# A change to a kernel

A Trainium2 kernel in raw Bass. Each change is traced through the code before it is run; then its result is given, and at the end why.

## The inputs

From the reference program:

~~~python
D_MODEL = 1024
BATCH = 1
SEQ = 512
DEPTH = 2
HEAD_DIM = 64
ROPE_DIM = HEAD_DIM // 4
ROPE_THETA = 500000.0
Q_BLOCK = 128
LN_EPS = 1e-5
DIFF_HEADS = 4
NSA_HEADS = 8
NSA_KV_HEADS = 2
NSA_CMP_LEN = 32
NSA_CMP_STRIDE = 16
NSA_CMP_HIDDEN = 256
NSA_SEL_LEN = 64
NSA_TOPK = 8
NSA_WINDOW = 512
NSA_Q_BLOCK = 64
NSA_N_BRANCH = 3
NSA_BIG = 1e4
NEG = -1e30
FOX_HEADS = D_MODEL // HEAD_DIM
FOX_WIDTH = FOX_HEADS * HEAD_DIM
D_FF = 4 * D_MODEL
ALPHA = (2 * DEPTH) ** 0.25
BETA = (8 * DEPTH) ** -0.25
N_EVEN = (DEPTH + 1) // 2
N_ODD = DEPTH // 2
DIFF_QK = DIFF_HEADS * 2 * HEAD_DIM
DIFF_V = DIFF_HEADS * 2 * HEAD_DIM
NSA_Q = NSA_HEADS * HEAD_DIM
NSA_KV = NSA_KV_HEADS * HEAD_DIM
EVEN_SPLITS = (DIFF_QK, DIFF_QK, DIFF_V, NSA_Q, NSA_KV, NSA_KV, NSA_KV, NSA_KV, NSA_KV, NSA_KV, NSA_HEADS * NSA_N_BRANCH)
EVEN_COLS = sum(EVEN_SPLITS)
EVEN_MIX = DIFF_V + NSA_Q
ODD_SPLITS = (FOX_WIDTH, FOX_WIDTH, FOX_WIDTH, FOX_HEADS)
ODD_COLS = sum(ODD_SPLITS)
DEPTH_2 = 1
def setup_inputs(seed=0):
    out = dict(first_inputs(seed))
    for name, value in second_inputs(seed + 1).items():
        if name != "x":
            out[name + "_2"] = value
    return out
def setup_inputs(seed=0):
    import zlib
    import numpy as np
    out = dict(_drawn_inputs(seed))
    spreads = {}
    factors = {'diff_subln': 23.651,
     'nsa_pe': 30.325,
     'nsa_cmp_b1': 56.516,
     'ctx_2': 8.0,
     'c_ctx_2': 8.0,
     'b_ada_2': 4.245,
     'ssd_conv_b_2': 8.0,
     'ssd_dt_bias_2': 3.251,
     'ssd_d_2': 35.161,
     'ssd_norm_w_2': 4.602,
     'pool_scale_2': 8.0,
     'ln1_b_2': 2.776,
     'ffn_conv_b_2': 8.0,
     'ln2_b_2': 2.852,
     'nsa_cmp_w1': 2.95}
    for name, (base, spread) in spreads.items():
        noise = np.random.default_rng([zlib.crc32(name.encode()), seed]).standard_normal(out[name].shape)
        drawn = base * np.exp(spread * noise) if base else spread * noise
        out[name] = __import__('jax').numpy.asarray(drawn.astype(out[name].dtype))
    for name, factor in factors.items():
        out[name] = (out[name] * factor).astype(out[name].dtype)
    return out
~~~

## The kernel

This version passes the check below. Parts that the changes do not touch are left out, as marked.

~~~python
import math
from contextlib import ExitStack
import numpy as np
import concourse.bass as bass
from concourse import mybir
F32 = mybir.dt.float32
F32R = mybir.dt.float32r
ALU = mybir.AluOpType
ACT = mybir.ActivationFunctionType
AX = mybir.AxisListType
P = 128
D = 1024
S = 512
TT = S // P
KT = D // P
HD = 64
# ... lines 17 to 21 left out
N_CMP = 31
# ... lines 23 to 33 left out
def shape_constants():
# ... lines 35 to 47 left out
    cmp_end = np.arange(N_CMP) * 16 + 31
# ... lines 49 to 64 left out
    parts = [("cos", cos), ("sin", sin), ("ident", np.eye(P)), ("swap", swap), ("causal", causal),
# ... lines 66 to 68 left out
    at, where = 0, {}
# ... lines 70 to 92 left out
class Stages:
    def __init__(self):
        self.total, self.base, self.before, self.own = {}, {}, {}, {}
    def add(self, stage, **counts):
        self.before[stage] = dict(self.total)
# ... lines 98 to 105 left out
def build(nc, A, out, debug=None):
# ... lines 107 to 151 left out
    SPLIT0, TILE0, at, tiles_at = {}, {}, 0, 0
    for stage, n, n_tiles in (("proj0", 24, 6), ("out0", 8, 6), ("mlp0", 64, 3), ("proj1", 28, 6), ("out1", 8, 6), ("mlp1", 64, 3), ("w_in", 20, 3), ("out2", 8, 6),
                              ("ffn2", 88, 2)):
        SPLIT0[stage], TILE0[stage] = at, tiles_at
        at, tiles_at = at + n, tiles_at + n_tiles
    FORGET = 1
    CONSTS = 2 * 16
    SMALL_INPUTS = 4 * 16
    GROUPS0 = ([("T", (0, 512), (("V", t, 0, 512), 1.0)) for t in range(TT)]
               + [("F", (m * P, m * P + P), (None, 1.0)) for m in range(4)]
               + [("F", (m * P, m * P + P), (None, -0.125)) for m in range(4)] * 2
               + [("F", (m * P, m * P + P), (("K", 4 + m) if m < 2 else None, 1.0)) for m in range(4)]
# ... lines 164 to 170 stand in the diff
        def sb(name, shape):
            return ctx.enter_context(nc.sbuf_tensor(name + "_sb", shape, F32))
        def pb(name):
            return ctx.enter_context(nc.psum_tensor(name, [P, 512], F32))
        def sem(name):
            return ctx.enter_context(nc.semaphore(name))
        X = sb("X", [P, TT, D])
        with ExitStack() as overlay:
            Hh, Hl, Wh, Wl, XTh, XTl, _, KSr, tabr = (overlay.enter_context(nc.sbuf_tensor(name, shape, F32R)) for name, shape in (
                ("hidden_high", [P, 16, S]), ("hidden_low", [P, 16, S]), ("weights_high", [P, 4, 1024]),
                ("weights_low", [P, 4, 1024]), ("xt_high", [P, KT, S]), ("xt_low", [P, KT, S]), ("under_raw", [P, KT, S]),
                ("staged_even", [P, 4, S]), ("table_rounded", [P, A["table"].shape[1]])))
        wide = sb("wide", [P, 32, S])
        SC = sb("SC", [P, 2, TT, S])
        PT = sb("PT", [P, TT, S])
        qb = sb("qb", [P, 2, S])
        kb = sb("kb", [P, 2, S])
        XT = sb("XT", [P, KT, S])
        ring = sb("ring", [P, 2, 4096])
        KS4 = sb("KS4", [P, 4, S])
        table = sb("table", [P, A["table"].shape[1]])
        raw = ring[:, 1, :].rearrange("p (s q n) -> p s q n", s=2, q=2)
        QT, KTT = wide[:, 0:8, :], wide[:, 8:16, :]
        x_raw = wide[:, 0:8, :]
        V = wide[:, 16:24, :].rearrange("p (t h) n -> p t (h n)", t=TT)
        O = wide[:, 24:32, :].rearrange("p (t h) n -> p t (h n)", t=TT)
        cols = sb("cols", [P, A["cols"].shape[1]])
        rows = sb("rows", [P, 2, D])
        stat = sb("stat", [P, TT, 2, 6])
        agg = sb("agg", [P, TT, 2])
        rstd = sb("rstd", [P, 4, TT])
        mnp, smp, rsp = (sb(name, [P, 2, TT, 2]) for name in ("mnp", "smp", "rsp"))
        og = sb("og", [P, TT, P])
        lamrow = og[:, 0:2, :].rearrange("p a (b n) -> p a b n", b=2)
        lam = sb("lam", [P, 8])
        gate = sb("gate", [P, TT, 24])
        w2 = sb("w2", [P, 2, 2, P])
        scratch = wide[:, 26:28, :].rearrange("p a b -> p (a b)")
        hc = scratch[:, 0:248].rearrange("p (a b) -> p a b", a=4)
        hc2 = scratch[:, 256:512].rearrange("p (a g n) -> p a g n", a=4, g=2)
        kcc = sb("kcc", [P, 2, 62])
        vcc = sb("vcc", [HD, P])
        crow = rows[0:16, :, :].rearrange("p a (b n) -> p (a b) n", n=S)
        ones = sb("ones", [P, P])
        cols2 = sb("cols2", [P, A["cols2"].shape[1]])
        modc = sb("modc", [P, 64])
        csil = sb("csil", [P, 2, 2, KT])
        bd = sb("bd", [P, 2, 256])
        poolw = sb("poolw", [P, 2, P])
        tks = sb("tks", [P, 160])
        ncs = sb("ncs", [P, TT, 16])
        ecs = sb("ecs", [P, TT, 16])
        nega = sb("nega", [16, 4])
        drow = sb("drow", [P, 8])
        ys = sb("ys", [P, 3, TT, 2])
        pcm = sb("pcm", [P, 2, 32])
# ... lines 227 to 233 stand in the diff
        G = [pb(f"G{i}") for i in range(4)]
        TR = [pb(f"TR{i}") for i in range(2)]
        OB = [pb(f"OB{i}") for i in range(2)]
        def tab(name, n=P):
            a, b = where[name]
            return table[0:n, a:b]
        act_buf = [tab("cos"), tab("sin")]
        ogf = og[:, :, :].rearrange("p a b -> p (a b)")
        ident = tab("ident")
        BANKS = [G, [TR[0], TR[1], OB[1], OB[0]]]
        FED = [TR, OB, G[0:2], G[2:4]]
# ... lines 245 to 253 left out
        act_out = sem("psum_emptied_by_scalar")
# ... lines 255 to 275 left out
        s_smalla = sem("scalar_small_steps")
# ... lines 277 to 344 left out
        def columns(stage, n):
            return slice(0, 8) if n >= {"proj1": 25, "w_in": 17}.get(stage, 1 << 30) else slice(0, 1024)
        def high_split(act, stage, n, i=0, first=False):
# ... lines 348 to 355 left out
            nc.scalar.activation(Wh[:, n % 4, c], raw_quarter(Q)[:, c], ACT.Copy).then_inc(w_hi, 1)
# ... lines 357 to 361 left out
        def turn_bank(t, h, stage=None):
            return G[2 * t + h] if stage == "x5" and t < 2 else (TR, OB)[t % 2][h]
# ... lines 364 to 373 left out
        C2 = dict(bada=16, dt_bias=80, a_log=81, fwd=82, bwd=83, conv=84, conv_b=108, norm=116, pool=120, ffn=122)
        def col(name, n=0, rows_=P):
            return cols2[0:rows_, C2[name] + n:C2[name] + n + 1]
        def tiles(a, b):
            return wide[:, a:b, :].rearrange("p a b -> p (a b)")
        xbcT, Z, Btok = wide[:, 0:8, :], wide[:, 11:15, :], wide[:, 15, :]
        CX = tiles(8, 11).rearrange("p (a b) -> p a b", b=CTX)
        STATE = wide[:, 8:10, :]
        CT = KS4[:, :, :].rearrange("p a (b n) -> p (a b) n", n=CTX)
        CTh, CTl = (Hl[:, a:a + 4, :].rearrange("p a (b n) -> p (a b) n", n=CTX) for a in (0, 4))
        fnetT, CXT = wide[:, 16:18, :], wide[:, 18:20, :]
        ctok = KS4[:, :, :].rearrange("p (t a) n -> p t (a n)", t=2)
        XW = wide[:, 20:24, :]
        Hn = O
        Hn1 = wide[:, 0:8, :].rearrange("p (t h) n -> p t (h n)", t=TT)
        XS, Y, FAB = wide[:, 24:28, :], wide[:, 28:32, :], wide[:, 28:32, :]
        XF, XB = wide[:, 0:4, :], wide[:, 16:20, :]
        MB = [PT, wide[:, 20:24, :]]
        def modulated(stage, t, h):
            return KS4[:, 2 * (t % 2) + h, :] if stage == "x4" else wide[:, 2 * t + h, :]
# ... lines 394 to 402 left out
        CR = rows[0:16, :, :].rearrange("p a b -> p (a b)")
# ... lines 404 to 406 left out
        def main_bank(n):
            return G[2 + n] if n < 2 else (TR + OB)[(n - 2) % 4]
# ... lines 409 to 411 left out
        SUMS = [wide[:, 15 + 16 * (m // 2), :] if m % 2 == 0 else KS4[:, m // 2, :] for m in range(4)]
        HALF = [x[:, :, :].rearrange("p a (b n) -> p (a b) n", b=2) for x in (Hh, Hl)]
        def up_bank(k):
            return (TR + OB)[k - 4] if 4 <= k < 8 else G[k % 4]
# ... lines 416 to 441 left out
        def fox_tensor(pe):
            def scores(n, t):
# ... lines 444 to 450 left out
                T_ = slice(t * P, (t + 1) * P)
                for i, (a, b) in enumerate(((x[:, 0, T_], x[:, 2, :]), (x[:, 0, T_], x[:, 3, :]), (x[:, 1, T_], x[:, 2, :]),
                                            (forget_ones, c))):
                    for e in range(2):
                        r = slice(e * HD, (e + 1) * HD)
# ... lines 456 to 460 left out
            def turn(n, k):
# ... lines 462 to 468 left out
                for x, e in enumerate(es):
                    for b in range(t + 1):
                        at = (x * (t + 1) + b) * P
                        mm = nc.tensor.transpose(TR[k % 2][:, at:at + P], pair_scores(n, e, t)[:, b * P:(b + 1) * P], ident)
                mm.then_inc(pair_turned, 1)
            def attended(n):
# ... lines 475 to 479 left out
                for b in range(TT):
                    for e in range(2):
                        c = (2 * n + e) * HD
                        mm = nc.tensor.matmul(OB[n % 2][e * HD:(e + 1) * HD, b * P:S], lhsT=V[:, b, c:c + HD], rhs=PTU[:, e, b, b * P:S],
# ... lines 484 to 501 left out
        def stage_high(act, n):
# ... lines 503 to 506 left out
            for x, src in ((0, QT), (2, KTT)):
                nc.scalar.activation(staged(n)[:, x, :], src[:, n, :], ACT.Copy).then_inc(staged_hi, 1)
        def fox_scalar(act):
            def exp(n, t):
                if n >= N_FOX:
                    return
                for e in range(2):
                    act.wait_ge(pair_least, 8 * n + 2 * t + e + 1)
                    p = pair_scores(n, e, t)
                    nc.scalar.activation(p, p, ACT.Exp, scale=-1.0, bias=mnp[:, n % 2, t, e:e + 1],
                                         accum_out=smp[:, n % 2, t, e:e + 1]).then_inc(pair_exp, 1)
            def scale(n):
                act.wait_ge(pair_rec, 4 * n + 4)
                for e in range(2):
                    p = pair_scores(n, e, 3)
                    nc.scalar.activation(p, p, ACT.Copy, scale=rsp[:, n % 2, 3, e:e + 1]).then_inc(pair_scaled_act, 1)
            def mixed_high(n):
# ... lines 524 to 526 left out
                nc.scalar.activation(mixed(n)[0], OB[n % 2][:, :], ACT.Copy).then_inc(mix_hi, 1)
# ... lines 528 to 540 left out
        def fox_vector(dve):
# ... lines 542 to 562 left out
            def mixed_low(n):
# ... lines 564 to 567 left out
                nc.vector.tensor_tensor(out=lo, in0=OB[n % 2][:, :], in1=hi, op=ALU.subtract).then_inc(mix_lo, 1)
# ... lines 569 to 615 left out
        def fox_rows(sp):
            sp.wait_ge(s_small, SMALL["fox"])
# ... lines 618 to 628 left out
        CMP_SLAB = [X[:, :, :].rearrange("p t n -> p (t n)"), ring[:, 1, :]]
# ... lines 630 to 659 left out
        def spread_bank(i):
            return OB[(i + 1) % 2]
        def even_bank(n):
            return OB[0 if n < N_DIFF else slot_of(n)[0] % 2]
        def even_tensor(pe, between):
# ... lines 665 to 680 left out
            def turn(n, k):
# ... lines 682 to 685 left out
                if t == "cmp":
                    pe.wait_ge(s_small, SMALL["pcmp"])
# ... lines 688 to 738 left out
            def spread(i):
                pe.wait_ge(even_roots, 1)
                if i == 0:
                    pe.wait_ge(s_small, SMALL["pcmp"])
# ... lines 743 to 779 left out
        def even_high(act, items):
            for j in items:
# ... lines 782 to 784 left out
                nc.scalar.activation(buf[:, at, :], src, ACT.Copy).then_inc(even_staged_hi, 1)
        def even_scalar(act, between):
# ... lines 787 to 794 left out
            def scale(n):
                act.wait_ge(even_rec, inverts_until(n, 2))
                for e in range(2):
                    p = pair_scores(n, e, 3)
                    nc.scalar.activation(p, p, ACT.Copy, scale=rsp[:, n % 2, 3, e:e + 1]).then_inc(even_scaled_act, 1)
            def use(n):
# ... lines 801 to 803 left out
                if n < N_DIFF:
                    nc.scalar.activation(wide[:, n, :], even_bank(n)[:, :], ACT.Copy).then_inc(even_used, 1)
# ... lines 806 to 808 left out
                elif slot_of(n)[1]:
                    nc.scalar.activation(mixed(4 + slot_of(n)[0])[0], even_bank(n)[:, :], ACT.Copy).then_inc(even_mix_hi, 1)
            def normed_high(i):
                act.wait_ge(even_normed, i + 1)
                nc.scalar.activation(mixed(i)[0], wide[:, 8 + i, :], ACT.Copy).then_inc(even_normed_hi, 1)
# ... lines 814 to 837 left out
        def even_vector(dve, between):
# ... lines 839 to 877 left out
            def copy(n, k):
# ... lines 879 to 881 left out
                if t == "cmp":
                    nc.vector.tensor_copy(wide[0:HD, 28 + es, :], TR[at % 2][0:HD, :]).then_inc(even_copied, 1)
# ... lines 884 to 896 left out
            def mixed_low(i):
                dve.wait_ge(even_mix_hi, i + 1)
                hi, lo = mixed(4 + i)
                nc.vector.tensor_tensor(out=lo, in0=OB[i % 2][:, :], in1=hi, op=ALU.subtract).then_inc(even_mix_lo, 1)
# ... lines 901 to 952 left out
        def even_gpsimd(gp):
# ... lines 954 to 966 left out
            def normed_low(i):
                gp.wait_ge(even_normed_hi, i + 1)
                hi, lo = mixed(i)
                tt(out=lo, in0=wide[:, 8 + i, :], in1=hi, op=ALU.subtract).then_inc(even_normed_lo, 1)
# ... lines 971 to 1141 left out
        def tensor_second(pe, stage_start, slab_wait, token_slab, token_slab_by_tile, normalized, first_quarters):
# ... lines 1143 to 1166 left out
            for n in range(2):
                main_product(n, slice(2 * P, S)).then_inc(quarters, 1)
# ... lines 1169 to 1341 left out
        def scalar_second(act, normalize):
            ac = nc.scalar.activation
            def modulated_high(stage, t, halves=(0, 1)):
                base = st(stage, "tr")
                scale0, shift0 = (8, 0) if stage == "x4" else (32, 24)
                for h in halves:
# ... lines 1348 to 1353 left out
                    for b in range(4):
                        f, c = 4 * h + b, slice(b * P, (b + 1) * P)
                        ac(y[:, c], turn_bank(t, h, stage)[:, c], ACT.Identity, scale=modc[:, scale0 + f:scale0 + f + 1],
                           bias=modc[:, shift0 + f:shift0 + f + 1]).then_inc(x_val, 1)
                    act.wait_ge(x_val, 4 * (X_HIGH[stage] - X_HIGH["x4"] + high_place(stage, t, h)))
                    ac(XTh[:, 4 * h:4 * h + 4, t * P:(t + 1) * P], y.rearrange("p (b c) -> p b c", b=4),
                       ACT.Copy).then_inc(xt_hi, 1)
# ... lines 1361 to 1527 left out
            def centre(m):
# ... lines 1529 to 1532 left out
                ac(SUMS[m % 4], up_bank(m)[:, :], ACT.Identity, scale=cols2[:, f + 4:f + 5], bias=cols2[:, f + 9:f + 10]).then_inc(act_out, 1)
            def gelu(p):
# ... lines 1535 to 1538 left out
            def high_hidden(p):
                if 0 <= p < 22:
# ... lines 1541 to 1543 left out
                    ac(hidden_both(HALF[0], p), SUMS[2 * (p % 2)].rearrange("p (a n) -> p a n", a=2), ACT.Copy).then_inc(hid_hi, 1)
# ... lines 1545 to 1563 left out
        def vector_second(dve, down_wait, layer_norm, first_half):
# ... lines 1565 to 1724 left out
            for b in range(4):
                dve.wait_ge(s_twoa, A2.of(f"ym{b}"))
                V2.do(f"yml{b}", stt(out=XTl[:, b, :], in0=(TR + OB)[b][:, :], scalar=col("norm", b), in1=XTh[:, b, :],
# ... lines 1728 to 1739 left out
            def modulated_second(t):
                dve.wait_ge(tr_ready, st("x5", "tr") + 2 * t + 2)
                y = modulated("x5", t, 1)
                for b in range(4):
                    f, c = 4 + b, slice(b * P, (b + 1) * P)
# ... lines 1745 to 1755 left out
            for m in range(0, 44, 2):
                for x, tap in enumerate((0, 1, 2, 3, 5, 6, 7, 8)):
                    for e in range(2):
                        if x == 0:
                            dve.wait_ge(act_out, a0 + m + e + 1)
# ... lines 1761 to 1763 left out
                        to = [slice(max(0, -d), n - max(0, d)) for d, n in ((dr, 8), (dc, GRID_W))]
                        of = [slice(max(0, d), n - max(0, -d)) for d, n in ((dr, 8), (dc, GRID_W))]
# ... lines 1766 to 1786 left out
        def _(sp):
# ... lines 1788 to 1810 left out
            sp.dma_start(cols[:, :], A["cols"]).then_inc(s_const, 16)
            sp.dma_start(X[:, :, :].rearrange("p t n -> p (t n)"), A["slabs"][0]).then_inc(slab_in[0], 16)
            def rope_partners(r):
                g = ROPED0[r][0]
                sp.wait_ge(act_out, st("proj0", "act") + g + 1)
# ... lines 1816 to 1819 left out
                for a in (0, 8, HD, HD + 8):
                    b = a + 8 if a % HD == 0 else a - 8
                    sp.dma_start(wide[b:b + 8, 30 + r % 2, :], wide[a:a + 8, 24 + r % 2, :]).then_inc(rope_moved[r % 2], 16)
            def shifted_copies():
                sp.wait_ge(act_out, st("proj0", "act") + 18)
# ... lines 1825 to 1846 left out
            sp.wait_ge(act_out, st("proj0", "act") + 24)
# ... lines 1848 to 1870 left out
        def _(gp):
            nc.gpsimd.memset(wide[:, 30:32, :], 0.0).then_inc(rope_zeroed, 1)
# ... lines 1873 to 1877 left out
            def gain_bias(n, gain, bias):
                if n:
                    gp.wait_ge(ln_dve, LN_PLACE[NORMS[n - 1], "bi", TT - 1])
                gp.dma_start(rows[:, 0, :], gain.partition_broadcast(P)).then_inc(gb_in, 16)
                gp.dma_start(rows[:, 1, :], bias.partition_broadcast(P)).then_inc(gb_in, 16)
            gp.wait_ge(s_const, CONSTS)
            for r, (g, *_) in enumerate(ROPED0):
                gp.wait_ge(act_out, st("proj0", "act") + g + 1)
                if r >= 2:
                    gp.wait_ge(rope_dve, 2 * (r - 2) + 2)
                nc.gpsimd.tensor_tensor(out=wide[:, 26 + r % 2, :], in0=wide[:, 24 + r % 2, :], in1=tab("cos"),
# ... lines 1889 to 1929 left out
        def _(pe):
            def slab_wait(s, pairs=0):
                pe.wait_ge(slab_in[s % 2], pairs * 16 + 16 * (s // 2 + 1))
            def stage_start(stage):
                a = st.before[stage].get("act", 0)
                v = st.before[stage].get("dve", 0)
                if a:
                    pe.wait_ge(act_out, a)
                if v:
                    pe.wait_ge(dve_out, v)
            def turn(stage, src, t):
                base = st(stage, "tr")
                for h in range(2):
# ... lines 1943 to 1946 left out
                    for b in range(4):
                        c = (4 * h + b) * P
                        mm = nc.tensor.transpose(turn_bank(t, h, stage)[:, b * P:(b + 1) * P], src[:, t, c:c + P], ident)
# ... lines 1950 to 1957 left out
            def first_quarters(before, tr_stage, stage, first_tile, outs):
                for t in range(first_tile, 2):
                    normalized(before, tr_stage, t)
                pe.wait_ge(act_out, st.before[stage]["act"])
                pe.wait_ge(tr_out, st(tr_stage, "tr") + 4)
                for c in (slice(0, 2 * P), slice(2 * P, S)):
# ... lines 1964 to 1981 left out
            def token_slab(stage, n0, banks, ready, width=512, between={}, feat=turned, unused=0, by_pairs=False):
                for p in range(4):
# ... lines 1984 to 1988 left out
                    for t, k in pairs:
                        if p == 0 and k == 0:
                            ready(t)
                        T_ = slice(t * P, (t + 1) * P)
# ... lines 1993 to 2001 left out
            def token_slab_by_tile(stage, n0, banks, feat, after, more=False):
                for t in range(TT):
                    T_ = slice(t * P, (t + 1) * P)
# ... lines 2005 to 2024 left out
            def ada_sums(part, j):
                pe.wait_ge(ada_steps, j * 8 + (32 * part + 8))
                for q in range(4):
                    mm = nc.tensor.matmul(OB[0][:, q:q + 1], lhsT=ogf[:, q * P:(q + 1) * P], rhs=ones[:, 0:1], start=True, stop=True)
                mm.then_inc(ada_cols, 1)
            def turn_context():
                pe.wait_ge(ln_norm, st("ln_ctx", "norm") + 2)
                pe.wait_ge(act_out, st("mlp1", "act") + 32)
                for b in range(KT):
                    for t in range(2):
                        mm = nc.tensor.transpose(G[b // 2][:, (b % 2) * CTX + t * P:(b % 2) * CTX + (t + 1) * P], ctok[:, t, b * P:(b + 1) * P], ident)
                    if b % 2:
                        mm.then_inc(tr_ready, 1)
            def mlp_products(stage, ada, after):
                Q, a, v, h = SPLIT0[stage], st(stage, "act"), st(stage, "dve"), st(stage, "hidden")
                for part, (up, down) in enumerate(PARTS[stage]):
                    if part:
                        pe.wait_ge(dve_out, v + 4)
                    def four(i, sum_behind=None, last_sum=True):
                        for m in range(4):
                            pe.wait_ge(w_lo, i * 4 + (Q + m + 1))
                            pe.wait_ge(act_out, i * 4 + (a + m - 3))
# ... lines 2047 to 2063 left out
                    for j in range(down - 4 * part):
# ... lines 2065 to 2069 left out
                        if j == (8 if part else 1):
                            pe.wait_ge(act_out, a)
# ... lines 2072 to 2076 left out
                        for k in range(2):
                            n = 2 * pair + k
                            pe.wait_ge(hidden, h + n + 1)
                            for t in range(TT):
                                T_ = slice(t * P, (t + 1) * P)
# ... lines 2082 to 2090 left out
            def bank_ready(g):
                if g >= 4:
                    pe.wait_ge(act_out, g - 3)
            def first_turned(k):
                pe.wait_ge(xt0_lo, k + 1)
                return turned(k)
            pe.wait_ge(rope_zeroed, 1)
            for _ in range(5):
                nc.tensor.matmul(OB[0][:, :], lhsT=wide[:, 30, 0:P], rhs=wide[:, 31, :], start=True, stop=True)
            for g in range(24):
                if GROUPS0[g][0] == "F":
                    bank_ready(g)
                    feature_tile("proj0", g, G[g % 4][:, :]).then_inc(quarters, 1)
                elif g % 4 == 0:
                    token_slab("proj0", g, G, lambda t: bank_ready(g + t), GROUPS0[g][1][1], feat=turned if g else first_turned)
# ... lines 2106 to 2123 stand in the diff
                pe.wait_ge(s_small_in, SMALL_INPUTS)
                for h in range(2):
                    nc.tensor.matmul(CB[:, 0:HD], lhsT=w2[:, 0, h, :], rhs=hc2[:, h, :, :].rearrange("p g n -> p (g n)"), start=(h == 0), stop=(h == 1))
                for h in range(2):
                    mm = nc.tensor.matmul(CB[0:HD, HD:P], lhsT=hc2[:, 2 + h, :, :].rearrange("p g n -> p (g n)"), rhs=w2[:, 1, h, 0:HD],
                                          start=(h == 0), stop=(h == 1))
                mm.then_inc(s_smallp, 1)
            def cmp_swap():
                pe.wait_ge(s_small, SMALL["kraw"])
                nc.tensor.matmul(CB[:, P:P + 62], lhsT=tab("swap"), rhs=kcc[:, 0, :], start=True, stop=True).then_inc(s_smallp, 1)
            def cmp_scores(x):
                pe.wait_ge(s_small, SMALL["krope"] + 2 * x)
                for i in range(2):
                    for t in range(TT):
                        c = i * 256 + t * HD
                        mm = nc.tensor.matmul(CB[:, c:c + 2 * N_CMP], lhsT=QT[:, 4 + 2 * x + i, t * P:(t + 1) * P],
# ... lines 2140 to 2154 left out
            for g in range(3, 16):
                pe.wait_ge(act_out, a0 + g - 2)
                feature_tile("proj1", FORGET + g, G[(g + 1) % 4][:, :]).then_inc(quarters, 1)
            for g in (16, 20):
                token_slab("proj1", FORGET + g, [G[(t + 1) % 4] for t in range(TT)], lambda t: pe.wait_ge(act_out, a0 + g + t - 2),
                           unused=3 if g == 20 else 0)
            pe.wait_ge(act_out, a0 + 25)
# ... lines 2162 to 2169 left out
        def _(act):
            def normalize(stage, src=X, dst=X, then=None, deferred=False):
# ... lines 2172 to 2174 left out
                def apply(t, dst, mark=""):
                    act.wait_ge(ln_dve, LN_PLACE[stage, "nm" + mark, t])
                    nc.scalar.activation(dst[:, t, :], src[:, t, :], ACT.Identity, scale=rstd[:, 2, t:t + 1],
                                         bias=rstd[:, 3, t:t + 1]).then_inc(ln_norm, 1)
# ... lines 2179 to 2188 left out
            def split_copy(stage, t):
                base = st(stage, "tr")
                for h in range(2):
                    act.wait_ge(tr_ready, base + 2 * t + h + 1)
                    nc.scalar.activation(XTh[:, 4 * h:4 * h + 4, t * P:(t + 1) * P], turn_bank(t, h)[:, :].rearrange("p (b c) -> p b c", b=4),
                                         ACT.Copy).then_inc(xt_hi, 1)
# ... lines 2195 to 2214 left out
            def modulate_context():
                act.wait_ge(s_two, V2.of("mod3"))
                act.wait_ge(tr_ready, st("x_ctx", "tr") + 4)
                for b in range(KT):
                    m = nc.scalar.activation(CT[:, b, :], G[b // 2][:, (b % 2) * CTX:(b % 2 + 1) * CTX], ACT.Identity,
                                             scale=modc[:, 56 + b:57 + b], bias=modc[:, 48 + b:49 + b])
                    if b % 2:
                        m.then_inc(tr_out, 1)
            def relu(stage, hooks={}):
                n, u = 0, 0
                q, a, h = st(stage, "quarters"), st(stage, "act"), st(stage, "hidden")
                def four(i, first=False):
                    for m in range(4):
# ... lines 2228 to 2232 left out
                        nc.scalar.activation(act_buf[m % 2], G[m][:, :], ACT.Relu).then_inc(act_out, 1)
                        act.wait_ge(act_out, i * 4 + (a + u + m + 1))
# ... lines 2235 to 2249 left out
            for n in range(4):
                act.wait_ge(xt_in[n], 16)
                for k in (2 * n, 2 * n + 1):
                    nc.scalar.activation(XTh[:, k, :], x_raw[:, k, :], ACT.Copy).then_inc(xt0_hi, 1)
# ... lines 2254 to 2256 left out
            for g in range(24):
# ... lines 2258 to 2261 left out
                if g == 8:
                    act.wait_ge(s_const, CONSTS)
                    act.wait_ge(s_small, SMALL["lam"])
                    nc.scalar.activation(lam[:, 2:4], lam[:, 0:2], ACT.Exp).then_inc(s_smalla, 1)
                if g == 20:
                    act.wait_ge(rope_dve, 2 * 5)
                    act.wait_ge(s_small, SMALL["windows"] + 2)
# ... lines 2269 to 2273 left out
                if dst is None:
# ... lines 2275 to 2277 left out
                    dst_ap, r = wide[:, 24 + r % 2, :], r + 1
                else:
                    dst_ap = KTT[:, dst[1], :] if dst[0] == "K" else V[:, dst[1], dst[2]:dst[3]]
                nc.scalar.activation(dst_ap, G[g % 4][:, 0:dst_ap.free_size()], ACT.Copy, scale=scale).then_inc(act_out, 1)
            act.wait_ge(act_out, 24)
            nc.scalar.activation(gate[:, :, :], V[:, :, 768:792], ACT.Exp, scale=-1.0).then_inc(s_smalla, 1)
            nc.scalar.activation(csil[:, 0, :, :].rearrange("p a k -> p (a k)"), cols2[:, 0:16], ACT.Exp, scale=-1.0).then_inc(s_smalla, 1)
            act.wait_ge(quarters, 24)
            act.wait_ge(rope_dve, 2 * len(ROPED0))
# ... lines 2287 to 2297 stand in the diff
            def cmp_exp():
                act.wait_ge(s_small, SMALL["scmp"])
                pcv = PC.rearrange("p i t g n -> p (i t g) n")[:, :, 0:N_CMP]
                nc.scalar.activation(pcv, pcv, ACT.Exp, scale=-1.0).then_inc(s_smalla, 1)
            even_scalar(act, {(1, 0): cmp_hidden_out, (1, 1): cmp_bias, (2, 0): cmp_tanh, (5, 0): cmp_exp})
            out_splits("out0", 2)
            norm_to_products("out0", "x1", "mlp0", True)
            relu("mlp0")
            norm_to_products("mlp0", "x2", "proj1", True)
            q0 = st("proj1", "quarters")
            act.wait_ge(quarters, q0 + FORGET)
            nc.scalar.activation(crow[:, 0, :], G[0][0:16, :], ACT.Identity, bias=cols[0:16, 4:5]).then_inc(act_out, 1)
            for g in range(24):
# ... lines 2311 to 2323 left out
                nc.scalar.activation(o, G[(g + 1) % 4][:, :], ACT.Copy, scale=sc_).then_inc(act_out, 1)
                if g == 0:
                    act.wait_ge(s_small, SMALL["fabs"])
                    nc.scalar.activation(crow[:, 2, :], crow[:, 1, :], ACT.Exp, scale=-1.0).then_inc(s_smalla, 1)
                elif g == 1:
                    act.wait_ge(s_smalla, SMALLA["fexp"])
                    nc.scalar.activation(crow[:, 1, :], crow[:, 2, :], ACT.Ln, bias=1.0).then_inc(s_smalla, 1)
                if g == 17:
                    act.wait_ge(act_out, st("proj1", "act") + 10)
                    stage_high(act, 0)
            act.wait_ge(quarters, q0 + 28)
            act.wait_ge(act_out, st("proj1", "act") + 25)
# ... lines 2336 to 2342 left out
        def _(dve):
            small = [0]
            def step(ins, wait=True):
                small[0] += 1
                ins.then_inc(s_small, 1)
                if wait:
                    dve.wait_ge(s_small, small[0])
            def mark(name, add=0):
                assert SMALL[name] == small[0] + add, (name, SMALL[name], small[0] + add)
# ... lines 2352 to 2381 left out
            def ada_move(part, j, less=0):
                dve.wait_ge(ada_cols, j + (4 * part + 1 - less))
                at = 48 + 4 * part if isinstance(j, int) and j - less == 3 else j * 4 + (12 * part - 4 * less)
                dst, bias = ((x[:, bass.ds(at + o, 4)] if not isinstance(at, int) else x[:, at + o:at + o + 4]) for x, o in ((modc, 0), (cols2, 16)))
                nc.vector.tensor_tensor(out=dst, in0=OB[0][:, 0:4], in1=bias, op=ALU.add).then_inc(ada_moved, 1)
# ... lines 2387 to 2408 left out
            def mlp(stage, alpha, ada, hooks={}):
                n, u = 0, 0
                q, h = st(stage, "quarters"), st(stage, "hidden")
                def four(part, i):
                    if not (isinstance(i, int) and (i == 0 or n == 0 and i < 3)):
                        ada_move(part, i, 1)
                    for m in range(4):
# ... lines 2416 to 2425 left out
                        at = bass.ds(i * 4 + m, 1) if not isinstance(i, int) else slice(4 * i + m, 4 * i + m + 1)
# ... lines 2427 to 2468 left out
            def layer_norm(stage, eps, src=X, residual_of=None, eps_then=None, hooks={}):
# ... lines 2470 to 2472 left out
                for op, t in LN_ORDER[stage][TT if started else 0:]:
# ... lines 2474 to 2502 left out
                    elif op == "ga":
# ... lines 2504 to 2507 left out
                        ins = nc.vector.scalar_tensor_tensor(out=X[:, t, :], in0=X[:, t, :], scalar=agg[:, t, 0:1], in1=rows[:, 0, :],
                                                             op0=ALU.subtract, op1=ALU.mult)
                    else:
                        own("ga", t)
                        dve.wait_ge(ln_std, scalar_place(stage, "root", t, ""))
                        ins = nc.vector.scalar_tensor_tensor(out=X[:, t, :], in0=X[:, t, :], scalar=r[:, 2, :], in1=rows[:, 1, :],
                                                             op0=ALU.mult, op1=ALU.add)
                    ins.then_inc(ln_dve, 1)
            for n in range(4):
                for k in (2 * n, 2 * n + 1):
                    dve.wait_ge(xt0_hi, k + 1)
                    nc.vector.tensor_tensor(out=XTl[:, k, :], in0=x_raw[:, k, :], in1=XTh[:, k, :], op=ALU.subtract).then_inc(xt0_lo, 1)
                if n < 3:
                    low_splits("proj0", range(n, n + 1))
# ... lines 2522 to 2532 stand in the diff
            step(nc.vector.tensor_tensor(out=lamrow[:, :, 0, :], in0=lamrow[:, :, 0, :], in1=lamrow[:, :, 1, :], op=ALU.mult))
            step(nc.vector.tensor_reduce(lam[:, 0:2], lamrow[:, :, 0, :], AX.X, ALU.add))
            mark("lam")
            step(nc.vector.tensor_scalar(cols[:, 37:38], cols[:, 37:38], 1.0 - LAM_INIT, None, ALU.mult))
            n = 9
            for r, (g, *dst) in enumerate(ROPED0):
                which, idx = dst
                if g == 18:
                    low_splits("proj0", range(n, 21))
                    n = 21
                    windows()
# ... lines 2544 to 2549 left out
                nc.vector.tensor_tensor(out=wide[:, 28 + r % 2, :], in0=wide[:, 30 + r % 2, :], in1=tab("sin"), op=ALU.mult).then_inc(rope_dve, 1)
                dve.wait_ge(rope_cos, r + 1)
                dve.wait_ge(rope_dve, 2 * r + 1)
                nc.vector.tensor_tensor(out=o, in0=wide[:, 26 + r % 2, :], in1=wide[:, 28 + r % 2, :], op=ALU.add).then_inc(rope_dve, 1)
            low_splits("proj0", range(n, 24))
            step(nc.vector.memset(PC, 0.0), wait=False)
            dve.wait_ge(rope_dve, 2 * len(ROPED0))
            step(nc.vector.memset(hc2, 0.0), wait=False)
            dve.wait_ge(s_smalla, 1)
            step(nc.vector.tensor_tensor(out=lam[:, 4:5], in0=lam[:, 3:4], in1=lam[:, 2:3], op=ALU.subtract))
            step(nc.vector.tensor_scalar(lam[:, 5:6], lam[:, 4:5], -LAM_INIT, None, ALU.add))
            x_ = hc[:, :, :].rearrange("p a b -> p (a b)")
# ... lines 2562 to 2564 left out
            pcv = PC.rearrange("p i t g n -> p (i t g) n")[:, :, 0:N_CMP]
            CB = OB[1]
            def gates():
                dve.wait_ge(s_smalla, SMALLA["silu"])
# ... lines 2569 to 2571 left out
                step(nc.vector.tensor_tensor(out=g, in0=g, in1=okt[:, :, 0:1].to_broadcast([P, TT, 8]), op=ALU.mult), wait=False)
# ... lines 2573 to 2576 left out
                step(nc.vector.tensor_tensor(out=cs_, in0=cc, in1=cols2[:, 0:16], op=ALU.mult), wait=False)
            def gelu_in():
                dve.wait_ge(act_out, 28)
                step(nc.vector.tensor_tensor(out=a_, in0=x_, in1=x_, op=ALU.mult))
                step(nc.vector.tensor_scalar(a_, a_, 0.044715, 1.0, ALU.mult, ALU.add))
                step(nc.vector.tensor_tensor(out=b_, in0=a_, in1=x_, op=ALU.mult), wait=False)
                mark("gelu_in")
            def gelu_out():
                dve.wait_ge(s_smalla, SMALLA["tanh"])
                step(nc.vector.tensor_scalar(a_, b_, 1.0, 0.5, ALU.add, ALU.mult))
                a4, x4 = a_.rearrange("p (m n) -> p m n", m=8), x_.rearrange("p (m n) -> p m n", m=8)
                step(nc.vector.tensor_tensor(out=hc2.rearrange("p a g n -> p (a g) n")[:, :, 0:N_CMP], in0=a4, in1=x4, op=ALU.mult), wait=False)
                mark("gelu")
            def keys_values():
                step(nc.vector.memset(kcc[:, 1, :], 0.0), wait=False)
                dve.wait_ge(s_smallp, 2)
                for g in range(2):
                    r = slice(g * 32, g * 32 + N_CMP)
                    step(nc.vector.tensor_copy(vcc[r, g * HD:(g + 1) * HD], CB[r, HD:P]), wait=False)
                step(nc.vector.tensor_copy(kcc[:, 0, :].rearrange("p (g n) -> p g n", g=2), CB[:, 0:HD].rearrange("p (g n) -> p g n", g=2)[:, :, 0:N_CMP]))
                mark("kraw")
                step(nc.vector.tensor_tensor(out=a_[:, 0:62], in0=kcc[:, 0, :], in1=tab("cmp_cos"), op=ALU.mult), wait=False)
            def key_rope():
                dve.wait_ge(s_smallp, 3)
                step(nc.vector.tensor_tensor(out=b_[:, 0:62], in0=CB[:, P:P + 62], in1=tab("cmp_sin"), op=ALU.mult))
                for g in range(2):
                    r, c = slice(g * HD, (g + 1) * HD), slice(g * N_CMP, (g + 1) * N_CMP)
                    step(nc.vector.tensor_tensor(out=kcc[r, 1, c], in0=a_[r, c], in1=b_[r, c], op=ALU.add), wait=False)
                mark("krope")
            def masked(x):
                dve.wait_ge(s_smallp, 4 + x)
                ps = CB[:, :].rearrange("p (i t c) -> p i t c", i=2, t=TT)
                for g in range(2):
                    step(nc.vector.tensor_tensor(out=PC[:, 2 * x:2 * x + 2, :, g, 0:N_CMP], in0=ps[:, :, :, g * N_CMP:(g + 1) * N_CMP],
                                                 in1=mkt.unsqueeze(1).to_broadcast([P, 2, TT, N_CMP]), op=ALU.add), wait=x + g == 2)
            def least_cmp():
                masked(1)
                step(nc.vector.tensor_reduce(pcm[:, 0, :], pcv, AX.X, ALU.min))
                step(nc.vector.tensor_tensor(out=pcv, in0=pcv, in1=pcm[:, 0, :].unsqueeze(2).to_broadcast([P, 32, N_CMP]), op=ALU.subtract), wait=False)
                mark("scmp")
            def scaled_cmp():
                dve.wait_ge(s_smalla, SMALLA["pexp"])
                step(nc.vector.tensor_reduce(pcm[:, 1, :], pcv, AX.X, ALU.add))
                step(nc.vector.reciprocal(pcm[:, 0, :], pcm[:, 1, :]))
                for g in range(2):
                    m = [pcm[:, x, :].rearrange("p (i t g) -> p i t g", i=4, t=TT)[:, :, :, g] for x in range(2)]
                    step(nc.vector.tensor_tensor(out=m[1], in0=m[0], in1=gate[:, :, 12 * g:12 * g + 12:3].rearrange("p t i -> p i t"), op=ALU.mult), wait=g == 1)
                step(nc.vector.tensor_tensor(out=pcv, in0=pcv, in1=pcm[:, 1, :].unsqueeze(2).to_broadcast([P, 32, N_CMP]), op=ALU.mult), wait=False)
                mark("pcmp")
            even_vector(dve, {(0, 1): gates, (2, 0): gelu_in, (2, 2): gelu_out, (3, 1): keys_values, (3, 2): key_rope,
# ... lines 2627 to 2633 left out
            dve.wait_ge(act_out, st("proj1", "act") + 1)
            step(nc.vector.tensor_scalar(crow[:, 2, :], crow[:, 0, :], -1.0, None, ALU.mult))
            step(nc.vector.tensor_tensor(out=crow[:, 1, :], in0=crow[:, 0, :], in1=crow[:, 2, :], op=ALU.max))
            mark("fabs")
            low_splits("proj1", range(4, 9))
            dve.wait_ge(s_smalla, SMALLA["fexp"])
            step(nc.vector.tensor_scalar(crow[:, 0, :], crow[:, 0, :], 0.0, None, ALU.min))
            dve.wait_ge(s_smalla, SMALLA["fexp"] + 1)
# ... lines 2642 to 2646 left out
            mark("fox")
# ... lines 2648 to 2682 left out
def kernel(**inputs):
# ... lines 2684 to 2704 left out
    cols = np.zeros((P, 38), np.float32)
    cols[:, 37] = a["diff_subln"][0]
    cols[:, 0:4] = a["nsa_cmp_b1"][0].reshape(4, P).T
    cols[0:16, 4] = a["fox_f_bias"][0]
    cols[:, 5:37] = a["nsa_pe"][0].reshape(2 * 16, P).T
# ... lines 2710 to 2741 left out
    arrays = {"x_features": x_features, "slabs": np.stack(slabs), "chunks": np.stack(chunks), "cols": cols, "table": table,
# ... lines 2743 to 2746 left out
    A = {n: nc.dram_tensor(n, v.shape, F32, kind="ExternalInput").ap() for n, v in arrays.items()}
# ... lines 2748 to 2752 left out
~~~

## The check

Each version is built for the chip and then run in the instruction-level simulator with its race detector on. The run must end, and the outputs must be finite and agree with the reference within bounds. A version can fail by a data race, a semaphore race, a deadlock, NaN or inf, wrong values, a read of memory that it has not written, or a refusal by the build. The simulator fills memory that was never written with NaN and refuses most reads of bytes that still belong to an earlier tile.

## Change 1, to the kernel above

~~~diff
--- before.py
+++ after.py
@@ -164,7 +164,7 @@
                + [("T", (0, 280), (("V", t, 512, 792), 1.0)) for t in range(TT)])
     ROPED0 = ([(4 + g, "k", g) for g in range(4)] + [(8 + g, "q", g) for g in range(8)]
               + [(18, "k", 6), (19, "k", 7)])
-    SMALL = dict(lam=2, windows=5, gelu_in=20, gelu=22, kraw=26, krope=30, scmp=36, pcmp=41, fabs=43, fox=48)
+    SMALL = dict(lam=2, windows=6, gelu_in=21, gelu=23, kraw=27, krope=31, scmp=37, pcmp=42, fabs=44, fox=49)
     SMALLA = dict(silu=3, hid=4, tanh=5, pexp=6, fexp=7)
     ctx = ExitStack()
     with ctx:
@@ -227,7 +227,7 @@
         rmsq = sb("rmsq", [P, 2, 16])
         PC = wide[:, 12:14, :].rearrange("p a b -> p (a b)").rearrange("p (i t g n) -> p i t g n", i=4, t=TT, g=2)
         def WIN(j):
-            return rows[:, :, :].rearrange("p a b -> p (a b)")[:, j * 992:(j + 1) * 992].rearrange("p (m g n) -> p m g n", m=16, g=2)
+            return rows[:, :, :].rearrange("p a b -> p (a b)")[:, j * 1024:(j + 1) * 1024].rearrange("p (m g n) -> p m g n", m=16, g=2)
         def raw_windows(j):
             a = KS4[:, 2 * j, 0:1]
             return bass.AP(tensor=a.tensor, offset=a.offset, ap=[list(a.ap[0]), [2, 16], [S, 2], [16, N_CMP]])
@@ -2106,18 +2106,22 @@
             pe.wait_ge(act_out, 24)
             pe.wait_ge(s_const, CONSTS)
             CB = OB[1]
-            hid = wide[0:62, 28, :]
+            hid = wide[:, 28, :]
             def cmp_hidden(j):
                 pe.wait_ge(s_small, SMALL["windows"] + j + 1)
                 slab_wait(SLAB["cmp"][0] + j)
                 for m in range(16):
-                    mm = nc.tensor.matmul(CB[0:62, j * 256:(j + 1) * 256], lhsT=WIN(j)[:, m, :, :].rearrange("p g n -> p (g n)"),
-                                          rhs=CMP_SLAB[j][:, m * 256:(m + 1) * 256], start=(m == 0), stop=(m == 15))
+                    r = m % 2 * HD
+                    mm = nc.tensor.matmul(CB[r:r + HD, j * 256:(j + 1) * 256], lhsT=WIN(j)[:, m, :, :].rearrange("p g n -> p (g n)"),
+                                          rhs=CMP_SLAB[j][:, m * 256:(m + 1) * 256], start=(m < 2), stop=(m >= 14))
                 mm.then_inc(quarters, 4)
             def cmp_turn():
                 pe.wait_ge(s_smalla, SMALLA["hid"])
                 for n in range(4):
-                    mm = nc.tensor.transpose(CB[:, n * 62:(n + 1) * 62], hid[:, n * P:(n + 1) * P], ident[0:62, 0:62])
+                    for x in range(2):
+                        r = slice(x * HD, (x + 1) * HD)
+                        mm = nc.tensor.matmul(CB[:, n * HD:(n + 1) * HD], lhsT=hid[r, n * P:(n + 1) * P], rhs=ident[r, r],
+                                              start=(x == 0), stop=(x == 1))
                 mm.then_inc(s_smallp, 1)
             def cmp_keys_values():
                 pe.wait_ge(s_small, SMALL["gelu"])
@@ -2287,11 +2291,12 @@
             even_high(act, staging_of(1))
             def cmp_hidden_out():
                 act.wait_ge(quarters, st("cmp", "quarters") + 8)
-                nc.scalar.activation(wide[0:62, 28, :], OB[1][0:62, :], ACT.Copy).then_inc(s_smalla, 1)
+                nc.scalar.activation(wide[:, 28, :], OB[1][:, :], ACT.Copy).then_inc(s_smalla, 1)
             def cmp_bias():
                 act.wait_ge(s_smallp, 1)
                 for n in range(4):
-                    nc.scalar.activation(hc[:, n, :], OB[1][:, n * 62:(n + 1) * 62], ACT.Identity, bias=cols[:, n:n + 1]).then_inc(act_out, 1)
+                    nc.scalar.activation(hc[:, n, :].rearrange("p (g n) -> p g n", g=2),
+                                         OB[1][:, n * HD:(n + 1) * HD].rearrange("p (g n) -> p g n", g=2)[:, :, 0:N_CMP], ACT.Identity, bias=cols[:, n:n + 1]).then_inc(act_out, 1)
             def cmp_tanh():
                 act.wait_ge(s_small, SMALL["gelu_in"])
                 nc.scalar.activation(scratch[:, 768:1016], scratch[:, 768:1016], ACT.Tanh, scale=math.sqrt(2 / math.pi)).then_inc(s_smalla, 1)
@@ -2522,11 +2527,12 @@
             def windows():
                 step(nc.vector.memset(ones[:, :], 1.0), wait=False)
                 step(nc.vector.memset(vcc[:, :], 0.0), wait=False)
+                step(nc.vector.memset(rows[:, :, :].rearrange("p a (b n) -> p (a b) n", n=32)[:, :, N_CMP:32], 0.0), wait=False)
                 mark("windows")
                 dve.wait_ge(cmp_in, 128)
                 for j in range(2):
                     pe_ = cols[:, 5 + 16 * j:21 + 16 * j].unsqueeze(2).unsqueeze(3).to_broadcast([P, 16, 2, N_CMP])
-                    step(nc.vector.tensor_tensor(out=WIN(j), in0=raw_windows(j), in1=pe_, op=ALU.add), wait=False)
+                    step(nc.vector.tensor_tensor(out=WIN(j)[:, :, :, 0:N_CMP], in0=raw_windows(j), in1=pe_, op=ALU.add), wait=False)
             low_splits("proj0", range(3, 9))
             dve.wait_ge(s_const, CONSTS)
             dve.wait_ge(s_small_in, SMALL_INPUTS)
~~~

### Trace

1. The diff, hunk by hunk.
 - `SMALL`: every mark from `windows` on rises by one.
 - `WIN(j)`: pitch 992 becomes 1024 floats of `rows`, so the shape is [P,16,2,32].
 - `cmp_hidden`: all of `wide[:, 28, :]` becomes `hid`. Even m writes partitions 0-63 of `CB` = `OB[1]`, and odd m writes 64-127.
 - `cmp_turn`: eight 64-partition matmuls against `ident[r, r]` replace four transposes.
 - `cmp_hidden_out`: copies 128 partitions instead of 62.
 - `cmp_bias`: reads blocks of 64 columns and skips the pads.
 - `windows()`: adds a memset of the pad columns, and the adds write only `0:N_CMP`.

2. Are the `SMALL` counts right? Two steps reach `mark("lam")` at 2, and the `cols[:, 37:38]` step makes 3. In `windows()`, `ones` makes 4, `vcc` 5 and the pad memset 6, and `mark("windows")` expects 6. The two adds make 7 and 8. The PC and hc2 memsets make 9 and 10, and lam 11 and 12. Later marks all move by one and no other step is added in the diff. The printed waits use the names, so they move too.

3. Does `WIN` fit? `rows` holds 2·1024 = 2048 floats. j=0 covers 0-1023 and j=1 covers 1024-2047. Each window block is 2·32 = 64 floats, and 16·64 = 1024, so the regrouping is exact.

4. Are the pads written before they are read? The view has 64 groups of 32, and column 31 of each is set to 0.0. For j=0, m=0, g=0 that is float 31; for the last block it is 2047. The adds touch columns 0-30, so they do not overlap the memset. PE waits for `SMALL["windows"] + j + 1` = 7, then 8, and both counts lie behind the memset's increment 6 on the same vector FIFO. The pads are covered.

5. Can the memset hit another user of `rows`? The adds already wrote nearly all of it at this place. The memset now precedes `dve.wait_ge(cmp_in, 128)`, but `cmp_in` feeds the raw windows, and the printed early code has no other `rows` user. `gain_bias` overwrites `rows` later; its first call is left out. Before the change, row 0 already overlapped `WIN(0)` and part of `WIN(1)`, and row 1 the rest of `WIN(1)`. The new tail needs the same last reader to finish.

6. `cmp_hidden`, j=0. m=0: r=0, start true, output [0:64, 0:256]. m=1: r=64, start true, output [64:128, 0:256]. m=2 and m=3 accumulate in their own halves. m=14 and m=15 carry stop.
 Does the start of m=1 clear the bits of m=0? The Trainium skill's PSUM page gives the zero region as the bank times the quadrants written. m=0 owns quadrants 0 and 1, m=1 owns 2 and 3, so they are separate. At j=1 the starts clear the bits of columns 0-255 as well, but those sums are complete and the data stays.

7. Do the two halves collide? All 128 contraction rows are used in both, so these are column tiles with disjoint partitions of one bank, which may write together. `attended` has this form with `OB[n % 2][e * HD:(e + 1) * HD, ...]`. M is 64 and the start partitions are 0 and 64, both legal.

8. Completion. Only m=15 increments `quarters` by 4. Matmuls complete in program order, so m=14 is finished as well. The scalar engine waits for `quarters` + 8, which needs both j.

9. `cmp_hidden_out` reads `OB[1][:, :]`. Partitions 0-127 and columns 0-511 are all written, so no NaN is read. It writes `wide[:, 28, :]`, whose earlier printed user is the rope scratch `wide[:, 28 + r % 2, :]`. `act.wait_ge(rope_dve, 2 * len(ROPED0))` closes that. The later `wide[0:HD, 28 + es, :]` use comes after the scores. Users in the left-out lines are not visible.

10. `cmp_turn` values. PE waits for `SMALLA["hid"]`. For n=0, x=0: lhsT is `hid[0:64, 0:128]` and rhs the 64×64 identity, giving hid[c, p]. x=1 adds hid[64+c, p]. The sum is the even-m part plus the odd-m part, as wanted. Columns are n·64 up to 255. The next start at n=1 meets a closed group.

11. `cmp_turn` timing. Where do x=0 and x=1 sit in the array? Their operands start at partitions 0 and 64 with K=64, so they are different row tiles. Both target `CB[:, n * HD:(n + 1) * HD]`, meaning the same bank, quadrants and 64 columns. Between them stands no wait, and only the final `mm` increments anything.
 The Trainium skill's TensorE page lets small-K matmuls in distinct row groups run concurrently, with starts about 4 ns apart. Its PSUM page says different row tiles may not access one bank at the same time, that software must order them, and that such writes raise `PSUM_COLLISION` at four or more columns. Does completion in order close this? No: that orders the ends, whereas the writes of both stream over overlapping time. The adjacent pairs n=0/x=1 and n=1/x=0 have the same form. The old transposes used one row placement and had no such pair.

12. `cmp_bias`. `hc[:, n, :]` has 62 = 2·31 elements, and the source view takes columns 0-30 and 32-62 of each 64 block. Shapes match, with four increments as before. `act.wait_ge(s_smallp, 1)` follows the last matmul, and later writes into `CB` wait for gelu, which waits for `act_out` 28.

13. Forecast. Counts, pads, layout and arithmetic all close. What remains is the row-tile pair in `cmp_turn`, two unordered writes to one PSUM bank at the same addresses. If the check models row tiles, it fails there as a bank conflict. If it treats the PE queue as fully ordered, the values are right and the version passes, which stays a large possibility.

Verdict before the run: it fails with a data race (chance of passing: 47 in 100).

### Result

The version failed with a data race.

~~~text
PsumBankConflict: PSUM bank conflict (core 0): PE WRITE(OB1) and the earlier PE WRITE(OB1) both use PSUM bank 7, partitions 0-31, and nothing orders them: the earlier instruction is PE instruction #700 and engine PE is only synchronized with PE instructions through #690. PSUM collision: two Tensor Engine matmuls from different row tiles (stationary operands at SBUF partitions 0 and 64, tiling mode 64x128) write the same PSUM bank quadrant (partitions 0-127 and 0-127) without ordering. The PE array runs different row tiles of one tiling mode concurrently; on trn2 this is NRT error 1004 (PSUM_COLLISION) at 4 or more fp32 columns per matmul and silently wrong sums at 1-2 columns.
Prior Instruction I-2084 :  PE Matmult wait:S[scalar_small_steps]>=4 out=[dt.float32@OB1_set:[[512, 128], [1, 64]]] in=[dt.float32@table_sb_set+1024:[[3444, 64], [1, 64]], dt.float32@wide_sb_set+14336:[[16384, 64], [1, 128]]] start_tensor_calc=True stop_tensor_calc=False tile_size=(64, 128) tile_position=(0, 0) 
Current Instruction I-2085 :  PE Matmult out=[dt.float32@OB1_set:[[512, 128], [1, 64]]] in=[dt.float32@table_sb_set+221504:[[3444, 64], [1, 64]], dt.float32@wide_sb_set+1062912:[[16384, 64], [1, 128]]] start_tensor_calc=False stop_tensor_calc=True tile_size=(64, 128) tile_position=(64, 0) 
~~~

## Trying a fix

Step 11 found this fault: PE instructions I-2084 and I-2085 are the `x` = 0 and `x` = 1 matmuls of `cmp_turn` at `n` = 0, at tile positions (0, 0) and (64, 0), both writing `OB1`. Each product needs one row placement, so all 128 rows must be contracted.

~~~diff
--- before.py
+++ after.py
@@ -2121,5 +2121,5 @@
                     for x in range(2):
                         r = slice(x * HD, (x + 1) * HD)
-                        mm = nc.tensor.matmul(CB[:, n * HD:(n + 1) * HD], lhsT=hid[r, n * P:(n + 1) * P], rhs=ident[r, r],
+                        mm = nc.tensor.matmul(CB[:, n * HD:(n + 1) * HD], lhsT=hid[:, n * P:(n + 1) * P], rhs=ident[:, r],
                                               start=(x == 0), stop=(x == 1))
                 mm.then_inc(s_smallp, 1)
~~~

With K = 128 every product occupies all row groups, so no pair of row tiles remains. Column j of `ident[:, r]` selects row j or 64 + j of `hid`, so the two products still sum the halves. The rows multiplied by zero are read too, but the copy writes all 128 partitions and the pads are zero. No count changes. The remaining risk is a left-out user of `rows` or `wide[:, 28, :]` that the first fault hid. Chance of passing: 90 in 100.

The patched version passed the check.

The run confirms that the conflict is gone and no second fault shows in the simulator; the patched version was not run on a chip. The patch cures the fault and adds no wait. It gives up the 64-row contraction of each product, keeping eight products. "so all 128 rows must be contracted" is too strong: ordering the row tiles would also serve, as would giving them separate banks and adding the two parts afterwards. No other printed place needs mending.

## Why change 1 failed

The rule that decides is in the message and in the Trainium skill's PSUM page: different row tiles of one tiling mode may not write one bank quadrant without ordering. Before the change each block of columns had one transpose, from partitions starting at 0, so there was a single row placement.

The fault would also count on a chip: at four or more columns the page reports error 1004, and here there are 64. The kernel was not run on one.

The trace in hindsight. The forecast was right, and step 11 decided it; completion order was rightly held insufficient. The recounts in steps 2 to 4 hold: windows at 6, PE waits of 7 and 8, 64 pad groups, 16·64 = 1024. Step 13's doubt, that the PE queue might count as fully ordered, is settled: the checker models row tiles. Steps 5 and 9 rested partly on left-out lines about users of `rows` and `wide[:, 28, :]`. The patched version keeps the column halves of `cmp_hidden`, the padded windows and the 128-partition copy, and passes the simulator.

To carry over. When a contraction is split into partition halves that accumulate in one PSUM region, compare the operands' start partitions: halves at 0 and 64 are different row tiles and may not write one bank quadrant unordered; ordering cures it, as do separate banks with the parts added afterwards, or one row placement with all 128 rows contracted, as in the patch, while output halves on disjoint partitions are column tiles and may share a bank.
